# A change to a kernel

A Trainium2 kernel in raw Bass. Each change is traced through the code before it is run; then its result is given, and at the end why.

## The inputs

From the reference program:

~~~python
D_MODEL = 1024
BATCH = 1
SEQ = 256
DEPTH = 2
MIX_WIDTH = D_MODEL
A_HEADS = 8
A_HEAD_DIM = 64
IDX_HEADS = 8
IDX_DIM = 64
TOPK_MAX = 256
Q_BLOCK = 128
B_HEADS = 4
B_KEY_DIM = 64
B_VAL_DIM = 128
GATE_RANK = 16
GATE_TAU = 16.0
CHUNK = 64
D_FF = 2816
N_EXPERTS = 8
TOP_K_EXPERTS = 2
MOE_BLOCK = 256
N_DENSE = (DEPTH + 1) // 2
N_MOE = DEPTH // 2
DN_ALPHA = (2 * DEPTH) ** 0.25
DN_BETA = (8 * DEPTH) ** -0.25
NORM_EPS = 1e-5
A_Q_W = A_HEADS * A_HEAD_DIM
A_K_W = A_HEAD_DIM
A_V_W = A_HEAD_DIM
I_Q_W = IDX_HEADS * IDX_DIM
I_K_W = IDX_DIM
I_W_W = IDX_HEADS
B_Q_W = B_HEADS * B_KEY_DIM
B_K_W = B_HEADS * B_KEY_DIM
B_V_W = B_HEADS * B_VAL_DIM
B_G_W = B_HEADS * B_VAL_DIM
B_A_W = GATE_RANK
SEG_WIDTHS = (A_Q_W, A_K_W, A_V_W, I_Q_W, I_K_W, I_W_W, B_Q_W, B_K_W, B_V_W, B_G_W, B_A_W)
VALUE_SEGS = (2, 8)
PROJ_WIDTH = A_Q_W + A_K_W + A_V_W + I_Q_W + I_K_W + I_W_W + B_Q_W + B_K_W + B_V_W + B_G_W + B_A_W
kernel_name = 'hybrid_dsa_gla_deepnorm_moe'
def setup_inputs(seed: int = 0) -> dict:
    key = jax.random.key(seed)
    ks = jax.random.split(key, 20)
    f32 = jnp.float32
    nrm = lambda k, shape: jax.random.normal(k, shape, f32)
    col_scale = jnp.concatenate([
        jnp.full((w,), DN_BETA if i in VALUE_SEGS else 1.0, f32) for i, w in enumerate(SEG_WIDTHS)])
    return {
        'x': nrm(ks[0], (BATCH, SEQ, D_MODEL)),
        'c': nrm(ks[1], (BATCH, D_MODEL)),
        'w_in': nrm(ks[2], (DEPTH, D_MODEL, PROJ_WIDTH)) * (D_MODEL ** -0.5) * col_scale,
        'w_a2': nrm(ks[3], (DEPTH, GATE_RANK, B_HEADS * B_KEY_DIM)) * (GATE_RANK ** -0.5),
        'b_a': 0.1 * nrm(ks[4], (DEPTH, B_HEADS * B_KEY_DIM)),
        'gla_norm_g': 1.0 + 0.1 * nrm(ks[5], (DEPTH, B_VAL_DIM)),
        'w_out': nrm(ks[6], (DEPTH, MIX_WIDTH, D_MODEL)) * (MIX_WIDTH ** -0.5) * DN_BETA,
        'w_mod': nrm(ks[7], (DEPTH, D_MODEL, 6 * D_MODEL)) * (D_MODEL ** -0.5) * 0.1,
        'b_mod': 0.01 * nrm(ks[8], (DEPTH, 6 * D_MODEL)),
        'ln_g': 1.0 + 0.1 * nrm(ks[9], (DEPTH, 2, D_MODEL)),
        'ln_b': 0.02 * nrm(ks[10], (DEPTH, 2, D_MODEL)),
        'ffn_w_gate': nrm(ks[11], (N_DENSE, D_MODEL, D_FF)) * (D_MODEL ** -0.5),
        'ffn_w_up': nrm(ks[12], (N_DENSE, D_MODEL, D_FF)) * (D_MODEL ** -0.5),
        'ffn_w_down': nrm(ks[13], (N_DENSE, D_FF, D_MODEL)) * (D_FF ** -0.5) * DN_BETA,
        'w_router': nrm(ks[14], (N_MOE, D_MODEL, N_EXPERTS)) * (D_MODEL ** -0.5),
        'b_router': 0.01 * nrm(ks[15], (N_MOE, N_EXPERTS)),
        'moe_w_gate': nrm(ks[16], (N_MOE, N_EXPERTS, D_MODEL, D_FF)) * (D_MODEL ** -0.5),
        'moe_w_up': nrm(ks[17], (N_MOE, N_EXPERTS, D_MODEL, D_FF)) * (D_MODEL ** -0.5),
        'moe_w_down': nrm(ks[18], (N_MOE, N_EXPERTS, D_FF, D_MODEL)) * (D_FF ** -0.5) * DN_BETA,
    }
def setup_inputs(seed=0):
    import zlib
    import numpy as np
    out = dict(_drawn_inputs(seed))
    spreads = {}
    factors = {'b_a': 4.067, 'b_mod': 2.701, 'b_router': 21.744}
    for name, (base, spread) in spreads.items():
        noise = np.random.default_rng([zlib.crc32(name.encode()), seed]).standard_normal(out[name].shape)
        drawn = base * np.exp(spread * noise) if base else spread * noise
        out[name] = __import__('jax').numpy.asarray(drawn.astype(out[name].dtype))
    for name, factor in factors.items():
        out[name] = (out[name] * factor).astype(out[name].dtype)
    return out
~~~

## The kernel

This version passes the check below. Parts that the changes do not touch are left out, as marked.

~~~python
from contextlib import ExitStack
import concourse.bass as bass
from concourse import mybir
F32 = mybir.dt.float32
F32R = mybir.dt.float32r
I32 = mybir.dt.int32
ALU = mybir.AluOpType
ACT = mybir.ActivationFunctionType
AX = mybir.AxisListType
P = 128
D = 1024
KT = D // P
# ... lines 13 to 15 left out
A_HEADS = 8
# ... lines 17 to 38 left out
ALPHA = (2 * DEPTH) ** 0.25
EPS = 1e-5
NEG = -1.0e30
FILL = -1.0e38
TAKEN = -3.0e38
SQ = 64 ** -0.5
BLK = 32
NBLK = P // BLK
AQ, AK, AV, IQ, IK, IW, BQ, BK, BV, BG, BA = 0, 512, 576, 640, 1152, 1216, 1224, 1480, 1736, 2248, 2760
U_BQ, U_BA, U_BK, U_IQ0, U_IQ1, U_KEYS, U_AQ0, U_AQ1, U_BV0, U_BV1, U_BG0, U_BG1 = range(12)
W_IN_UNITS = [(BQ, 256), (BA - RANK, 2 * RANK), (BK, 256), (IQ, 256), (IQ + 256, 256), (IK, 72), (AQ, 256), (AQ + 256, 256),
              (BV, 256), (BV + 256, 256), (BG, 256), (BG + 256, 256)]
NIN = len(W_IN_UNITS)
W_OUT_ORDER = (0, 2, 1, 3)
NU = NIN + len(W_OUT_ORDER)
PLAIN = 2
NSPLIT = NU - PLAIN
KW = 200
MODS = [(0, 2), (0, 3), (0, 4), (1, 0), (1, 1), (1, 3), (1, 4), (0, 5), (1, 2), (1, 5)]
FIRST_MOD = 2
GATES = {2: 0, 9: 1, 10: 2, 11: 3}
MOD_ROWS = [(m + FIRST_MOD, l, a, k) for m, (l, a) in enumerate(MODS) for k in range(KT)]
ROWS_DENSE, ROWS_MIX1 = 24, 64
ROWS_AT_STEP = (0, 5, 5, 5, 5, 4, 4, 4, 4, 4, 0)
MOD_AT_STEP = {3: 5, 5: 6, 6: 7, 8: 8}
FIRST_ROWS = [(1, k) for k in range(4)] + [(a, k + 4 * a) for k in range(4) for a in (1, 0)] + [(0, k) for k in range(4, 8)]
X_AFTER = (9, 11)
# ... lines 66 to 74 stand in the diff
YT_BANK, YT_PAIR = (6, 7, 0, 3), (2, 3, 0, 1)
HEAD_GROUPS = [(0, range(p, 8, 2), 128) for p in range(2)] + [(1, range(g + p, g + p + 4, 2), 256) for g in (0, 4) for p in range(2)]
NG = len(HEAD_GROUPS)
def hybrid_decoder(nc, x, c, w_in, w_a2, b_a, gla_norm_g, w_out, w_mod, b_mod, ln_g, ln_b,
                   ffn_w_gate, ffn_w_up, ffn_w_down, w_router, b_router,
                   moe_w_gate, moe_w_up, moe_w_down, out):
    ctx = ExitStack()
    with ctx:
        top = [16640]
        def place(name, shape, dt=F32, at=None):
            size = 4
            for n in shape[1:]:
                size *= n
            size = (size + 31) // 32 * 32
            if at is None:
                at = top[0]
                top[0] += size
            return nc.alloc_sbuf_tensor_at(name, shape, dt, offset=at)
        def sem(name):
            return ctx.enter_context(nc.semaphore(name))
        x_sb = place("x_sb", [P, TT, D])
        hTH_at = top[0]
        hT_H = place("hT_H", [P, KT, T], F32R)
        hTL_at = top[0]
        hT_L = place("hT_L", [P, KT, T], F32R)
        hfull_at = top[0]
        hfull = place("hfull", [P, KT, T])
        ycat_at = top[0]
# ... lines 103 to 137 left out
        nmax = place("nmax", [P, TT, A_HEADS])
        rsum = place("rsum", [P, TT, A_HEADS])
        rinv = place("rinv", [P, TT, A_HEADS])
# ... lines 141 to 150 left out
        over = top[0]
# ... lines 152 to 160 left out
        d10_H = place("d10_H", [P, 2, D], F32R, at=over - 24 * 1024)
        d10_L = place("d10_L", [P, 2, D], F32R, at=over - 16 * 1024)
        hidT10_H = place("hidT10_H", [P, 2, 2, P], F32R, at=over + 24 * 1024)
        hidT10_L = place("hidT10_L", [P, 2, 2, P], F32R, at=over + 26 * 1024)
# ... lines 165 to 167 left out
        top[0] = over
# ... lines 169 to 187 left out
        dsel1 = place("dsel1", [P, T])
        prob0 = place("prob0", [P, A_HEADS, P])
        prob1 = place("prob1", [P, A_HEADS, T])
        pT0 = place("pT0", [P, 8, P])
        kfac = place("kfac", [P, 2, 2, NBLK, P])
        qfP = place("qfP", [P, 2, 2, T])
        qxP = place("qxP", [P, 2, 2, P])
        kx = place("kx", [P, 2, P])
        at_sb = place("at_sb", [P, 3, 512])
        assert top[0] <= end, (top[0] - end)
        assert end <= 229344, end
        pT1 = place("pT1", [P, 16, P], at=hfull_at)
        top[0] = end
        one_G = place("one_G", [P, TT, SLOTS])
        one_S = place("one_S", [P, T], F32R)
        rank_tab = place("rank_tab", [P, TT, PASSES * NE + 1])
        gate_tab = place("gate_tab", [P, TT, PASSES * NE + 1])
        rt = [place(f"rt{i}", [P, TT, NE]) for i in range(10)]
        v2 = place("v2", [P, 6, TT])
        tick = place("tick", [P, 8])
        npass_f = place("npass_f", [P, 4])
        npass_i = place("npass_i", [P, 2], I32)
        assert top[0] <= 229344, top[0]
        spare_at = top[0]
        mod_first = place("mod_first", [P, KT, 2 * D], at=over)
        top[0] = spare_at
# ... lines 214 to 220 stand in the diff
        u_raw = [place(f"u_raw{i}", [P, KT, UNITC], at=at) for i, at in enumerate(u_at)]
        u_low = [place(f"u_low{i}", [P, KT, UNITC], F32R, at=at) for i, at in enumerate(u_at)]
        u_high = [place(f"u_high{i}", [P, KT, UNITC], F32R, at=at) for i, at in enumerate(uh_at)]
        raw_at = [over + 8192 * i for i in (0, 1, 2, 3, 6, 7, 8, 9, -6, -5, -4, -3, -2, -1)]
        assert over + 80 * 1024 <= end
        raw_w = [place(f"raw_w{i}", [P, 2, WMAX], at=raw_at[i]) for i in range(NRAW)]
        one_P = place("one_P", [P, TT, 2, SLOTS], F32R, at=over + 40 * 1024)
        heT = place("heT", [P, 6, P], at=hidT_at)
        he = place("he", [P, GROUPS, 256], at=hidT_at + 8192)
        xg = place("xg", [P, 2, KT, SLOTS], at=hTH_at)
        y_sum = place("y_sum", [P, D], at=hTL_at)
        last_G = place("last_G", [P, TT, GROUPS, P], at=hTL_at)
        gate3_half = place("gate3_half", [P, 512], at=hTL_at + 4096)
        last_S = place("last_S", [P, GROUPS, T], at=hTH_at)
        y_last = place("y_last", [P, GROUPS, 512], at=hfull_at)
        score, dsel, prob, relu = [score0, score1], [dsel0, dsel1], [prob0, prob1], [relu_a, relu_b]
        xH0 = place("xH0", [P, D], F32R, at=rows_at)
        xH1 = place("xH1", [P, D], F32R, at=over + 32 * 1024)
        xL0 = place("xL0", [P, D], F32R, at=over + 36 * 1024)
        xL1 = place("xL1", [P, D], F32R, at=hfull_at + 4096)
        xH, xL = [xH0, xH1], [xL0, xL1]
        XB, XB_ORDER = ((4, 5), (6, 3)), ((0, 0), (1, 0), (1, 1), (0, 1))
        yH = place("yH", [P, D], F32R, at=hfull_at)
        yL = place("yL", [P, D], F32R, at=spare_at + 4096)
        gate3_row = mod_acc[0]
        bank = [ctx.enter_context(nc.psum_tensor(f"bank{i}", [P, 512], F32)) for i in range(8)]
        s = {}
        for name in """const c_ld x_ld stage_ld stage2_ld small_ld rows_ld wa2_ld pads stageT cols_rd cact mod_sum ik row_rd mod_ps modT x_ln xT_ps hfull hT_H hT_L
            brow_ld gn_ld wH wL proj evac idx_ps relu idxacc dve_chain act_chain pool_chain z_ps az decay
            qe ke kx_e kfac_rd gla_in hfull_a lnm wo at_ps at_sb at_msk o_ps ssq rms lg_ps lg_sb nmax pexp pt_ps pt_sb pv_ps ycat
            yT_ps yT_H yT_L mv rstd x_n g3 stored
# ... lines 252 to 264 left out
        def row_landed(n):
            return 16 + 16 * sum(ROW_BUF[i] == ROW_BUF[n] for i in range(n + 1))
        def row_before(n):
            return max((i for i in range(n) if ROW_BUF[i] == ROW_BUF[n]), default=None)
# ... lines 269 to 277 left out
        def unit_parts(l, u):
            if u >= NIN:
                a = W_OUT_ORDER[u - NIN] * UNITC
# ... lines 281 to 298 left out
            g = FIRST + n
            return pr * landed(g, g + PER_PAIR - NRAW, False) + landed(g % NRAW, g, ends)
        def hidden_place(c, a, b, g):
            if TILES[c] == 8:
                return 2 * g + b, 32 * a
            n = g * 3 + a
            return (2 * (n // 4) + b, 32 * (n % 4)) if n < 8 else (4, 32 * b)
        @block.sync
        def _(sp):
            for i, (a, k) in enumerate(FIRST_ROWS):
                sp.dma_start(mod_first[:, k, a * D:(a + 1) * D], w_mod[0, k * P:(k + 1) * P, a * D:(a + 1) * D]).then_inc(mod_ld[i], 16)
                if i == 0:
                    sp.dma_start(c_col[:], c.rearrange("a (j p) -> p (a j)", p=P), allow_slow_non_contiguous=True).then_inc(s["c_ld"], 16)
                if i in X_AFTER:
                    t = X_AFTER.index(i)
                    sp.dma_start(x_sb[:, t, :], x[0, t * P:(t + 1) * P, :]).then_inc(s["x_ld"], 16)
            def load_mod_rows(*rows):
                for n in rows:
                    m, l, a, k = MOD_ROWS[n]
                    mix = int(n >= ROWS_MIX1)
                    before = row_before(n)
                    if before is not None:
                        sp.wait_ge(s["row_rd"], before + 1)
                    if n == 0:
                        sp.wait_ge(s["mod_ps"], 1)
                    if n in (6, 66):
# ... lines 325 to 332 stand in the diff
                        sp.wait_ge(s["x_ln"], 2)
                    if n == ROWS_MIX1:
                        sp.wait_ge(s["x_ln"], 4)
                    sp.dma_start(mod_row[mix][ROW_BUF[n]][:], w_mod[l, k * P:(k + 1) * P, a * D:(a + 1) * D])\
                        .then_inc(row_ld[ROW_BUF[n]], 16)
            def unit_load(l, u):
                if u >= 4:
                    sp.wait_ge(s["proj"], l * NU + u - 3)
                elif l:
                    if u < 2:
                        sp.wait_ge(s["f_guL"], 2 * (STEPS - 2))
                    elif u == 2:
                        sp.wait_ge(s["f_gu"], 2 * (STEPS - 1))
                    else:
                        sp.wait_ge(s["f_d"], 4 * STEPS)
# ... lines 348 to 355 stand in the diff
                    load_mod_rows(*rows_after_unit[l].get(u, ()))
            mixer_loads(0)
            def dense_gu(q):
                if q == 0:
                    sp.wait_ge(s["yT_L"], 4)
                elif q == 1:
                    sp.wait_ge(s["proj"], NU)
                elif q == 2:
                    sp.wait_ge(s["row_rd"], 22)
                else:
                    sp.wait_ge(s["f_guL"], 2 * (q - 2))
                b = (q + 1) % 2
                f = slice(q * FC, (q + 1) * FC)
                g_in, u_in = gate_up_in(q)
                sp.dma_start(g_in, ffn_w_gate[0, :, f].rearrange("(k p) f -> p k f", p=P)).then_inc(f_ld["g"][2 if q == 2 else b], 16)
                sp.dma_start(u_in, ffn_w_up[0, :, f].rearrange("(k p) f -> p k f", p=P)).then_inc(f_ld["u"][2 if q == 2 else b], 16)
            load_mod_rows(*range(14, ROWS_DENSE))
            dense_gu(0)
            dense_gu(1)
            for q in range(STEPS):
                if 1 <= q < STEPS - 1:
                    dense_gu(q + 1)
                if q >= 2:
                    sp.wait_ge(s["f_dL"], 2 * (q - 1))
                sp.dma_start(raw_d[q % 2][:], ffn_w_down[0, q * FC:(q + 1) * FC, :].rearrange("(k p) f -> p k f", p=P))\
                    .then_inc(f_ld["d"][q % 2], 16)
# ... lines 382 to 385 left out
            sp.wait_ge(s["yT_L"], 8)
# ... lines 387 to 435 left out
        def _(pool):
# ... lines 437 to 471 left out
            def norm_power(ph):
                for t in range(TT):
                    pool.wait_ge(s["mv"], ph * TT + t + 1)
                    link(pool.tensor_scalar(veps[:, t:t + 1], mv[:, t, 1:2], EPS, None, ALU.add))
                    rows = pool.tensor_tensor(rstd[:, t:t + 1], veps[:, t:t + 1], half_neg[:, 0:1], ALU.pow)
# ... lines 477 to 516 left out
        def _(act):
# ... lines 518 to 525 left out
            def conv_unit(l, u):
                act.wait_ge(w_ld[u % 4], unit_landed(l, u))
                if u >= PLAIN + 3:
                    act.wait_ge(s["proj"], l * NU + u - 2)
                elif l:
                    act.wait_ge(s["f_gu"], 2 * (STEPS - 1))
                dst, src = u_high[(u - PLAIN) % 3], u_raw[u % 4]
                if u == U_KEYS:
                    A(dst[:, :, 0:P], src[:, :, 0:P], ACT.Copy).then_inc(s["wH"], 1)
                else:
                    A(dst[:], src[:], ACT.Copy).then_inc(s["wH"], 1)
            def evacuate(l, u):
                b = bank[4 + u % 2]
                act.wait_ge(s["proj"], l * NU + u + 1)
                two = b[:].rearrange("p (a t) -> p a t", a=2)
                if u in (U_IQ0, U_IQ1):
                    v = u - U_IQ0
                    last = A(iqT[:, 2 * v:2 * v + 2, :], two, ACT.Copy, scale=SQ)
                elif u in (U_AQ0, U_AQ1):
                    v = u - U_AQ0
                    last = A(aqT[:, 2 * v:2 * v + 2, :], two, ACT.Copy, scale=SQ)
                elif u == U_KEYS:
                    A(ikP[0:64, 0, :], b[64:128, 0:T], ACT.Copy)
                    A(ikP[64:128, 1, :], b[64:128, 0:T], ACT.Copy)
                    own = b[:, T:T + 144].rearrange("p (t h) -> p t h", t=2)
                    A(iw[:], own[:, :, 0:8], ACT.Copy, scale=8 ** -0.5).then_inc(s["ik"], 1)
                    A(akP[0:64, 0, :], b[0:64, 0:T], ACT.Copy)
                    A(akP[64:128, 1, :], b[0:64, 0:T], ACT.Copy)
                    last = A(av[:], own[:, :, 8:72], ACT.Copy)
                elif u == U_BQ:
                    last = A(bqT[:], two, ACT.Copy, scale=SQ)
                elif u == U_BK:
                    last = A(bkT[:], two, ACT.Copy)
                elif u == U_BA:
                    last = A(baT[:], b[:, 0:T], ACT.Copy)
                elif u in (U_BV0, U_BV1):
                    v = u - U_BV0
                    last = A(bv[:, :, v * 256:v * 256 + 256], two, ACT.Copy)
                else:
                    v = u - U_BG0
                    last = A(sbg[:, :, v * 256:v * 256 + 256], two, ACT.Silu)
                last.then_inc(s["evac"], 1)
# ... lines 568 to 603 left out
            def soft_exp(l, t, heads):
                act.wait_ge(s["nmax"], l * TT + t + 1)
                for h in heads:
                    last = A(prob[t][:, h, :], prob[t][:, h, :], ACT.Exp, bias=nmax[:, t, h:h + 1],
                             accum_out=rsum[:, t, h:h + 1])
                last.then_inc(s["pexp"], 1)
            def prob_copy(l, g):
                act.wait_ge(s["pt_ps"], l * NG + g + 1)
                dst = pT0[:, 4 * g:4 * g + 4, :] if g < 2 else pT1[:, 4 * (g - 2):4 * (g - 2) + 4, :]
                A(dst, bank[PT_BANK[g]][:].rearrange("p (a b) -> p a b", a=4), ACT.Copy).then_inc(s["pt_sb"], 1)
            def mixer(l):
                conv_unit(l, U_BK)
# ... lines 616 to 618 left out
                conv_unit(l, U_IQ0)
                evacuate(l, U_BQ)
                evacuate(l, U_BA)
                conv_unit(l, U_IQ1)
                decay_in(l)
                evacuate(l, U_BK)
                conv_unit(l, U_KEYS)
                decay_out(l)
                evacuate(l, U_IQ0)
                conv_unit(l, U_AQ0)
                decay_keys(l)
                evacuate(l, U_IQ1)
                conv_unit(l, U_AQ1)
                evacuate(l, U_KEYS)
                for k in range(NG):
                    act.wait_ge(s["idx_ps"], l * NG + k + 1)
                    if k >= 2:
                        act.wait_ge(s["idxacc"], l * NG + k - 1)
                    A(relu[k % 2][:], bank[k % 4][:], ACT.Relu).then_inc(s["relu"], 1)
                act.wait_ge(s["at_ps"], 3 * l + 3)
                A(at_sb[:, 2, :], bank[2][:], ACT.Copy).then_inc(s["at_sb"], 1)
                conv_unit(l, U_BV0)
                evacuate(l, U_AQ0)
                conv_unit(l, U_BV1)
                evacuate(l, U_AQ1)
                conv_unit(l, U_BG0)
                soft_exp(l, 0, range(A_HEADS))
                evacuate(l, U_BV0)
                conv_unit(l, U_BG1)
                evacuate(l, U_BV1)
                conv_unit(l, NIN)
# ... lines 650 to 673 stand in the diff
                b = (q + 1) % 2
                if q == 1:
                    act.wait_ge(s["proj"], NU)
                else:
                    act.wait_ge(s["f_gu"], 2 * (q - 1))
                for i, k in enumerate("gu"):
                    act.wait_ge(f_ld[k][2 if q == 2 else b], 16 if q == 2 else 16 * (q // 2 + q % 2))
                    A(gu_H[b][:, :, i * FC:(i + 1) * FC], gate_up_in(q)[i], ACT.Copy).then_inc(s["f_guH"], 1)
            normalise(0)
            high_of_tokens(1)
            def dense_conv_d(q, dst):
                act.wait_ge(f_ld["d"][q % 2], 16 * (q // 2 + 1))
                for j in range(2):
                    if 1 <= q < STEPS - 1:
                        act.wait_ge(s["f_d"], 4 * q)
                    A(dst[:, j, :], raw_d[q % 2][:, j, :], ACT.Copy).then_inc(s["f_dH"], 1)
            def hidden_high(t, b, dst):
                A(dst[:, t], bank[b][:, 0:256].rearrange("p (a t) -> p a t", a=2), ACT.Copy).then_inc(s["f_tH"], 1)
            for q in range(STEPS):
                if q + 1 < STEPS:
                    dense_conv_gu(q + 1)
                act.wait_ge(s["f_gu"], 2 * q + 1)
                if q >= 1:
                    act.wait_ge(s["f_hid"], 2 * q - 1)
                A(silu_g[:, 0, :], bank[0][:, 0:FC], ACT.Silu).then_inc(s["f_silu"], 1)
                if q >= 1:
# ... lines 700 to 796 left out
        def _(pe):
# ... lines 798 to 815 left out
                        kt = 4 * b + i
                        last = nc.tensor.transpose(bank[TOKEN_BANK[ph][t][b]][:, i * P:(i + 1) * P],
                                                   ycat[:, t, kt * P:(kt + 1) * P], ident[:])
                    last.then_inc(s["xT_ps"], 1)
            def token_tile(ph, t, kt):
                if kt < 4:
                    pe.wait_ge(s["hfull"], ph * KT + 4 * t + kt + 1)
                else:
                    pe.wait_ge(s["hfull_a"], (ph - 1) * KT + 4 * t + kt - 3)
            def gate_sum(m, banks):
                for h, b in enumerate(banks):
                    last = mm(bank[b][:], ones[:, 0:P], mod_acc[m % 2][:, h * 512:(h + 1) * 512], start=True, stop=True)
                last.then_inc(s["mod_ps"], 1)
            pe.wait_ge(s["const"], 1)
            pe.wait_ge(s["stage_ld"], 32)
            nc.tensor.transpose(bank[7][:, 0:P], stage[:], ident[:]).then_inc(s["stageT"], 1)
            def sum_chunk(acc, o):
                for k in range(KT):
                    last = mm4(o[:, k:k + 1], acc[:, k * P:(k + 1) * P], ones[:, 0:1], start=True, stop=True)
                return last
            pe.wait_ge(s["mod_sum"], 1)
            sum_chunk(ycat[:, 1, :], bank[6][:, KT:2 * KT])
            pe.wait_ge(s["cols_rd"], 1)
            pe.wait_ge(s["stage2_ld"], 32)
            nc.tensor.transpose(bank[7][:, 0:P], stage2[:], ident[:]).then_inc(s["stageT"], 1)
            pe.wait_ge(s["x_ld"], 32)
# ... lines 842 to 848 stand in the diff
                    if l and u == U_BQ:
                        for t in range(TT):
                            tok = slice(t * P, (t + 1) * P)
                            for ct in range(2):
                                for kt in KT_ORDER:
                                    if ct == 0:
                                        token_tile(2 * l, t, kt)
                                    last = mm(b[:, ct * T + t * P:ct * T + (t + 1) * P], u_raw[u % 4][:, kt, ct * P:(ct + 1) * P],
                                              hfull[:, kt, tok], start=(kt == KT_ORDER[0]), stop=(kt == KT_ORDER[-1]))
                                if t == 0 and ct == 0:
                                    transposed_tile(2 * l, 1)
                    elif u == U_BA:
                        for kt in range(KT):
                            q = kt % 4 * BLK
                            last = mm(b[q:q + BLK, 0:T], u_raw[u % 4][:, kt, 0:BLK], hfull[:, kt, :], start=(kt < 4), stop=(kt >= 4))
                    else:
                        for ct in range(2):
                            for kt in range(KT):
                                if ct == 0:
                                    pe.wait_ge(s["hfull"], kt + 1)
                                last = mm(b[:, ct * T:(ct + 1) * T], u_raw[u % 4][:, kt, ct * P:(ct + 1) * P], hfull[:, kt, :],
                                          start=(kt == 0), stop=(kt == KT - 1))
                    last.then_inc(s["proj"], 1)
                    return
                WH, WL, W = u_high[(u - PLAIN) % 3], u_low[u % 4], u_raw[u % 4]
                pe.wait_ge(s["wL"], l * NSPLIT + u - PLAIN + 1)
                if u == PLAIN:
                    pe.wait_ge(s["hT_L"], 4 * l + 2)
                pe.wait_ge(s["evac"], l * NIN + u - 1)
                if u in (U_BV0, U_BV1, U_BG0, U_BG1):
                    for t in range(TT):
                        tok = slice(t * P, (t + 1) * P)
# ... lines 881 to 886 stand in the diff
                        for kt in range(KT):
                            last = mm3(b[:, ct * T:(ct + 1) * T], WH[:, kt, cc], WL[:, kt, cc],
                                       hT_H[:, kt, :], hT_L[:, kt, :], kt == 0, kt == KT - 1)
                    if u == U_KEYS:
                        for t in range(TT):
                            for kt in range(KT):
                                last = mm4(b[:, T + t * 72:T + (t + 1) * 72], hfull[:, kt, t * P:(t + 1) * P], W[:, kt, P:KW],
                                           start=(kt == 0), stop=(kt == KT - 1))
                last.then_inc(s["proj"], 1)
            def project_out(l, i, kts, tiles=range(TT)):
                u, v = NIN + i, W_OUT_ORDER[i]
                pe.wait_ge(s["wL"], l * NSPLIT + u - PLAIN + 1)
                WH, WL = u_high[(u - PLAIN) % 3], u_low[u % 4]
                for t in tiles:
                    tok, o = slice(t * P, (t + 1) * P), bank[4 + 2 * t + v // 2][:, (v % 2) * 256:(v % 2 + 1) * 256]
                    for kt in kts:
                        last = mm3(o, hT_H[:, kt, tok], hT_L[:, kt, tok], WH[:, kt, :], WL[:, kt, :],
                                   kt == 4, kt == 3)
                if kts[-1] == 3:
                    last.then_inc(s["proj" if t else "wo"], 1)
            def head_products(l, lhsT, rhs, groups, free, signal):
                for k in groups:
                    t, heads, keys = HEAD_GROUPS[k]
                    if k >= 4:
                        pe.wait_ge(s[free], l * NG + k - 2)
                    for i, h in enumerate(heads):
# ... lines 913 to 917 left out
            def prob_transposes(l, g):
                for i in range(4):
                    n = 4 * (g - 2) + i
                    src = prob0[:, 4 * g + i, :] if g < 2 else prob1[:, n // 2, (n % 2) * P:(n % 2 + 1) * P]
                    last = nc.tensor.transpose(bank[PT_BANK[g]][:, i * P:(i + 1) * P], src, ident[:])
                last.then_inc(s["pt_ps"], 1)
# ... lines 924 to 931 left out
            def mixer(l):
                if l:
                    transposed_tile(2 * l, 0)
                project(l, U_BQ)
                project(l, U_BA)
                pe.wait_ge(s["evac"], l * NIN + U_BA + 1)
# ... lines 938 to 941 left out
                for u in (U_BK, U_IQ0, U_IQ1, U_KEYS):
                    project(l, u)
                pe.wait_ge(s["ik"], l + 1)
                head_products(l, iqT, ikP, range(0, NG, 2), "relu", "idx_ps")
                pe.wait_ge(s["gla_in"], l + 1)
                for tb in range(2):
# ... lines 948 to 953 left out
                    last.then_inc(s["at_ps"], 1)
                pe.wait_ge(s["relu"], l * NG + 3)
# ... lines 956 to 958 left out
                last.then_inc(s["at_ps"], 1)
                for u in (U_AQ0, U_AQ1):
                    project(l, u)
                pe.wait_ge(s["evac"], l * NIN + U_AQ1 + 1)
                pe.wait_ge(s["relu"], NG * (l + 1))
                pe.wait_ge(s["at_sb"], l + 1)
                head_products(l, aqT, akP, range(0, 4, 2), "lg_sb", "lg_ps")
                project(l, U_BV0)
                head_products(l, aqT, akP, range(4, NG, 2), "lg_sb", "lg_ps")
                project(l, U_BV1)
                pe.wait_ge(s["pexp"], 3 * l + 1)
                pe.wait_ge(s["at_msk"], 2 * l + 2)
                prob_transposes(l, 0)
                prob_transposes(l, 1)
                project(l, U_BG0)
                pe.wait_ge(s["evac"], l * NIN + U_BV1 + 1)
                pe.wait_ge(s["pt_sb"], l * NG + 2)
                pe.wait_ge(s["at_sb"], l + 1)
                for h in range(B_HEADS):
                    e = slice(h * B_DV, (h + 1) * B_DV)
                    last = mm(bank[6][:, e], at_sb[:, 0, e], bv[:, 0, e], start=True, stop=True)
                last.then_inc(s["o_ps"], 1)
                for h in range(B_HEADS):
                    e = slice(h * B_DV, (h + 1) * B_DV)
                    mm(bank[7][:, e], at_sb[:, 1, e], bv[:, 1, e], start=True, stop=False)
                    last = mm(bank[7][:, e], at_sb[:, 2, e], bv[:, 0, e], start=False, stop=True)
                last.then_inc(s["o_ps"], 1)
                pe.wait_ge(s["lg_sb"], l * NG + 3)
# ... lines 987 to 1002 stand in the diff
                last.then_inc(s["pv_ps"], 1)
                for i in range(4):
# ... lines 1005 to 1016 stand in the diff
                        project_out(l, i, range(0, 4), (t,))
                        if l == 0 and i == 2 + t:
                            m = i + 1
                            pe.wait_ge(s["row_rd"], (m - 1) * KT)
                            sum_chunk(mod_acc[m % 2], bank[3 * t][:, 0:KT]).then_inc(s["mod_ps"], 1)
                        elif l and t and i == 2:
                            pe.wait_ge(s["row_rd"], len(MOD_ROWS))
                            gate_sum(11, (0, 3))
            def gate_up(b, sH, sL, buf):
                for kt in range(KT):
                    last = mm3(b[:], sH(kt), sL(kt), gu_H[buf][:, kt, :], gu_L[buf][:, kt, :], kt == 0, kt == KT - 1)
                return last
            def hidden_transposes(t, b):
                for j in range(2):
                    last = nc.tensor.transpose(b[:, j * P:(j + 1) * P], hid[:, t, j * P:(j + 1) * P], ident[:])
                return last
            def down(t, j, y, first, last_of_all):
                hH, hL, dH, dL = (hidT10_H, hidT10_L, d10_H, d10_L) if last_of_all is not None else (hidT_H, hidT_L, d_H, d_L)
                for h in range(2):
                    cc = slice(h * 512, (h + 1) * 512)
                    last = mm3(y[h][:], hH[:, t, j, :], hL[:, t, j, :], dH[:, j, cc], dL[:, j, cc], first, bool(last_of_all))
                return last
            mixer(0)
            transposed_tile(1, 0)
            ybank = [[bank[2], bank[3]], [bank[5], bank[6]]]
            def gate_up_plain(t):
# ... lines 1043 to 1052 left out
            for q in range(STEPS):
# ... lines 1054 to 1077 left out
                if q < STEPS - 1:
                    pe.wait_ge(s["f_hid"], 2 * q + 1)
                    if q in MOD_AT_STEP:
                        m = MOD_AT_STEP[q]
                        pe.wait_ge(s["row_rd"], (m - 1) * KT)
# ... lines 1083 to 1089 left out
            for t in range(2):
# ... lines 1091 to 1094 left out
                if t == 0:
# ... lines 1096 to 1098 left out
                    pe.wait_ge(s["row_rd"], ROWS_MIX1)
                    gate_sum(9, (0, 1))
# ... lines 1101 to 1264 left out
        def _(dve):
# ... lines 1266 to 1333 left out
            def condition_rows(rows):
                for n in rows:
                    m, l, a, k = MOD_ROWS[n]
                    row, acc = mod_row[int(n >= ROWS_MIX1)][ROW_BUF[n]], mod_acc[m % 2][:]
                    dve.wait_ge(row_ld[ROW_BUF[n]], row_landed(n))
                    if n:
                        dve.wait_ge(s["row_rd"], n)
                    if k == 0:
                        if m >= 4:
                            dve.wait_ge(s["mod_ps"], m - 2)
                        last = V.tensor_scalar(acc, row[:], c_act[:, 0:1], None, ALU.mult)
                    else:
                        last = V.scalar_tensor_tensor(out=acc, in0=row[:], scalar=c_act[:, k:k + 1], in1=acc,
                                                      op0=ALU.mult, op1=ALU.add)
                    last.then_inc(s["row_rd"], 1)
            def low_unit(l, u):
                dve.wait_ge(s["wH"], l * NSPLIT + u - PLAIN + 1)
                H, L, src = u_high[(u - PLAIN) % 3], u_low[u % 4], u_raw[u % 4]
                if u == U_KEYS:
                    V.tensor_tensor(L[:, :, 0:P], src[:, :, 0:P], H[:, :, 0:P].bitcast(F32), ALU.subtract).then_inc(s["wL"], 1)
                else:
                    V.tensor_tensor(L[:], src[:], H[:].bitcast(F32), ALU.subtract).then_inc(s["wL"], 1)
# ... lines 1356 to 1384 left out
            def indexer(l):
                for k, (t, heads, keys) in enumerate(HEAD_GROUPS):
                    dve.wait_ge(s["relu"], l * NG + k + 1)
# ... lines 1388 to 1397 left out
                    dve.wait_ge(s["idxacc"], l * NG + k + 1)
# ... lines 1399 to 1433 left out
            def decay_products(l):
                dve.wait_ge(s["evac"], l * NIN + U_BK + 1)
# ... lines 1436 to 1448 left out
            def logits(l, groups):
                for k in groups:
                    t, heads, keys = HEAD_GROUPS[k]
                    dve.wait_ge(s["lg_ps"], l * NG + k + 1)
# ... lines 1453 to 1456 left out
                    last.then_inc(s["lg_sb"], 1)
                    if k in (1, NG - 1):
                        dve.wait_ge(s["lg_sb"], l * NG + k + 1)
                        V.tensor_reduce(nmax[:, t, :], prob[t][:], AX.X, ALU.max, negate=True).then_inc(s["nmax"], 1)
            def masked(l):
                for tb in range(2):
                    dve.wait_ge(s["at_ps"], 3 * l + tb + 1)
# ... lines 1464 to 1466 left out
            def attended(l, t, b):
                dve.wait_ge(s["pv_ps"], l * TT + t + 1)
                link(V.reciprocal(rinv[:, t, :], rsum[:, t, :]))
                return V.tensor_tensor(ycat[:, t, 0:512].rearrange("p (h e) -> p h e", h=A_HEADS),
                                       bank[b][:].rearrange("p (h e) -> p h e", h=A_HEADS),
                                       rinv[:, t, :].unsqueeze(2).broadcast_to([P, A_HEADS, 64]), ALU.mult)
# ... lines 1473 to 1479 left out
            def mixer(l):
# ... lines 1481 to 1483 left out
                    low_of_tokens(ph)
                low_unit(l, U_BK)
                if l == 0:
                    dve.wait_ge(s["stageT"], 2)
                    link(V.tensor_copy(ln_cols[:], bank[7][:, 0:64]))
                low_unit(l, U_IQ0)
                if l:
                    norm_out(1)
                else:
                    condition_rows(range(0, 2))
                low_unit(l, U_IQ1)
                if l == 0:
                    condition_rows(range(2, 4))
                decay(l)
                decay_keys(l)
                low_unit(l, U_KEYS)
                decay_products(l)
                low_unit(l, U_AQ0)
                low_unit(l, U_AQ1)
                condition_rows(range(64, 66) if l else range(4, 6))
                indexer(l)
                masked(l)
                select(0)
                low_unit(l, U_BV0)
                logits(l, (0, 1))
                low_unit(l, U_BV1)
# ... lines 1510 to 1532 stand in the diff
                low_unit(l, NIN + 3)
                condition_rows(range(76, 80) if l else range(16, 24))
                if l == 0:
                    dve.wait_ge(s["mod_ps"], 3)
                    conditioning(0, 3, bank[0][:, 0:KT]).then_inc(s["modT"], 1)
                def terms(t):
                    for h in range(2):
                        dve.wait_ge(s["proj" if t else "wo"], l * NU + NIN + 3 + h if t else 2 * l + 1 + h)
                        cc = slice(h * 512, (h + 1) * 512)
                        last = V.tensor_tensor(ycat[:, t, cc], bank[4 + 2 * t + h][:], g_row[:, cc], ALU.mult)
                    link(last)
                layer_norm(ph, terms)
            mixer(0)
            def dense_low_gu(q):
                b = (q + 1) % 2
                for i in range(2):
                    cc = slice(i * FC, (i + 1) * FC)
                    dve.wait_ge(s["f_guH"], 2 * q + i - 1)
                    V.tensor_tensor(gu_L[b][:, :, cc], gate_up_in(q)[i], gu_H[b][:, :, cc].bitcast(F32), ALU.subtract)\
                        .then_inc(s["f_guL"], 1)
            def dense_low_d(q, L, H):
                for j in range(2):
                    dve.wait_ge(s["f_dH"], 2 * q + j + 1)
                    V.tensor_tensor(L[:, j, :], raw_d[q % 2][:, j, :], H[:, j, :].bitcast(F32), ALU.subtract)                        .then_inc(s["f_dL"], 1)
            def hidden_low(t, b, L, H):
                V.tensor_tensor(L[:, t], bank[b][:, 0:256].rearrange("p (a t) -> p a t", a=2),
                                H[:, t].bitcast(F32), ALU.subtract).then_inc(s["f_tL"], 1)
            for q in range(STEPS):
# ... lines 1561 to 1579 left out
                condition_rows(step_rows(q))
# ... lines 1581 to 1767 left out
~~~

## The check

Each version is built for the chip and then run in the instruction-level simulator with its race detector on. The run must end, and the outputs must be finite and agree with the reference within bounds. A version can fail by a data race, a semaphore race, a deadlock, NaN or inf, wrong values, a read of memory that it has not written, or a refusal by the build. The simulator fills memory that was never written with NaN and refuses most reads of bytes that still belong to an earlier tile.

## Change 1, to the kernel above

~~~diff
--- before.py
+++ after.py
@@ -66,9 +66,9 @@
 HF0, HF1, YC0, YC1, X0 = range(5)
 NROWBUF = X0 + 8
 HF, YC = [HF0, HF1], [YC0, YC1]
-ROW_BUF = (YC + YC + YC + HF + YC + HF + HF + [X0 + i for i in range(8)] + HF
+ROW_BUF = (YC + YC + YC + HF + YC + [X0 + 2, X0 + 3] + HF + [X0 + i for i in range(8)] + HF
            + (HF + YC) * 10
-           + YC + HF + YC + HF + HF + [X0 + i for i in range(4)] + HF)
+           + YC + HF + YC + [X0 + 4, X0 + 5] + HF + [X0 + i for i in range(4)] + HF)
 PT_BANK = (6, 7, 0, 1, 3, 0)
 TOKEN_BANK = {1: ((1, 2), (4, 5)), 2: ((0, 1), (2, 3)), 3: ((1, 2), (0, 3))}
 KT_ORDER = (4, 5, 6, 7, 0, 1, 2, 3)
@@ -214,7 +214,8 @@
         mod_acc = [place(f"mod_acc{i}", [P, D]) for i in range(2)]
         assert top[0] <= 229344, top[0]
         mod_row = [[place(f"mod_row{l}_{i}", [P, D], at=at) for i, at in enumerate(
-            [hfull_at, hfull_at + 4096, ycat_at, ycat_at + 4096] + [over + (32 if l else 48) * 1024 + 4096 * j for j in range(4 if l else 8)])]
+            [hfull_at, hfull_at + 4096, ycat_at, ycat_at + 4096] + [over + (32 if l else 48) * 1024 + 4096 * j for j in range(4 if l else 8)]
+            + [over + 56 * 1024, over + 60 * 1024] * l)]
             for l in range(DEPTH)]
         u_at = [over - 48 * 1024, over - 40 * 1024, over - 8 * 1024, hidT_at]
         uh_at = [over - 32 * 1024, over - 24 * 1024, over - 16 * 1024]
@@ -325,8 +326,12 @@
                         sp.wait_ge(s["proj"], mix * NU + U_KEYS + 1)
                     if n in (12, 72):
                         sp.wait_ge(s["pv_ps"], 2 * mix + 2)
-                    if n in (14, 74):
-                        sp.wait_ge(s["yT_L"], 4 * mix + 4)
+                    if n in (10, 70):
+                        sp.wait_ge(s["at_ps"], 3 * mix + 3)
+                    if n == 14:
+                        sp.wait_ge(s["pv_ps"], 2)
+                    if n == 74:
+                        sp.wait_ge(s["yT_L"], 8)
                     if n == ROWS_DENSE:
                         sp.wait_ge(s["hT_L"], 4)
                         sp.wait_ge(s["f_gu"], 2)
@@ -348,8 +353,8 @@
                 for src, at in unit_parts(l, u):
                     sp.dma_start(u_raw[u % 4][:, :, at:at + src.shape[-1]], src.rearrange("(k p) f -> p k f", p=P))\
                         .then_inc(w_ld[u % 4], 16)
-            rows_after_unit = ({3: (0, 1), 4: (2, 3), 5: (4, 5), 8: (6, 7), 9: (8, 9), 14: (10, 11), 15: (12, 13)},
-                               {5: (64, 65), 8: (66, 67), 9: (68, 69), 14: (70, 71), 15: (72, 73)})
+            rows_after_unit = ({3: (0, 1), 4: (2, 3), 5: (4, 5), 8: (6, 7), 9: (8, 9, 10, 11), 15: (12, 13)},
+                               {5: (64, 65), 8: (66, 67), 9: (68, 69, 70, 71), 15: (72, 73)})
             def mixer_loads(l):
                 for u in range(NU):
                     unit_load(l, u)
@@ -650,24 +655,25 @@
                 for g in range(2):
                     prob_copy(l, g)
                 evacuate(l, U_BG0)
-                conv_unit(l, NIN + 1)
+                soft_exp(l, 1, range(0, 4))
+                soft_exp(l, 1, range(4, 8))
                 for t in range(TT):
                     act.wait_ge(s["o_ps"], l * TT + t + 1)
                     for h in range(B_HEADS):
                         last = A(relu[t][:, h * B_DV:(h + 1) * B_DV], bank[6 + t][:, h * B_DV:(h + 1) * B_DV], ACT.Square,
                                  accum_out=ssq[:, t, h:h + 1])
                     last.then_inc(s["ssq"], 1)
-                soft_exp(l, 1, range(0, 4))
-                soft_exp(l, 1, range(4, 8))
-                evacuate(l, U_BG1)
-                act.wait_ge(s["row_rd"], 72 if l else 12)
+                conv_unit(l, NIN + 1)
+                act.wait_ge(s["row_rd"], 68 if l else 8)
                 for g in range(2, NG):
                     prob_copy(l, g)
-                conv_unit(l, NIN + 2)
+                evacuate(l, U_BG1)
                 for i, b in enumerate(YT_BANK):
                     act.wait_ge(s["yT_ps"], 4 * l + i + 1)
                     k = 2 * YT_PAIR[i]
                     A(hT_H[:, k:k + 2, :], bank[b][:].rearrange("p (a t) -> p a t", a=2), ACT.Copy).then_inc(s["yT_H"], 1)
+                    if i == 1:
+                        conv_unit(l, NIN + 2)
                 conv_unit(l, NIN + 3)
             mixer(0)
             def dense_conv_gu(q):
@@ -842,7 +848,7 @@
             transposed_tokens(x_sb, "xT_ps")
             pe.wait_ge(s["mod_sum"], 2)
             sum_chunk(ycat[:, 0, :], bank[6][:, 0:KT]).then_inc(s["mod_ps"], 1)
-            def project(l, u):
+            def project(l, u, between=None):
                 b = bank[4 + u % 2]
                 if u < PLAIN:
                     pe.wait_ge(w_ld[u % 4], unit_landed(l, u))
@@ -881,6 +887,8 @@
                         for kt in range(KT):
                             last = mm3(b[:, t * 256:(t + 1) * 256], hT_H[:, kt, tok], hT_L[:, kt, tok],
                                        WH[:, kt, :], WL[:, kt, :], kt == 0, kt == KT - 1)
+                        if t == 0 and between:
+                            between()
                 else:
                     for ct in range(1 if u == U_KEYS else 2):
                         cc = slice(ct * P, (ct + 1) * P)
@@ -987,16 +995,19 @@
                 for h in range(A_HEADS):
                     last = mm4(bank[2][:, h * 64:(h + 1) * 64], pT0[:, h, :], av[:, 0, :], start=True, stop=True)
                 last.then_inc(s["pv_ps"], 1)
-                project(l, U_BG1)
-                pe.wait_ge(s["lg_sb"], l * NG + NG)
-                for g in range(2, NG):
-                    if g % 2 == 0:
-                        pe.wait_ge(s["pexp"], 3 * l + 1 + g // 2)
-                    if g == NG - 1:
-                        pe.wait_ge(s["pt_sb"], l * NG + 3)
-                    prob_transposes(l, g)
-                pe.wait_ge(s["pt_sb"], l * NG + NG)
+                def prob_blocks():
+                    pe.wait_ge(s["lg_sb"], l * NG + NG)
+                    for g in range(2, NG - 1):
+                        if g % 2 == 0:
+                            pe.wait_ge(s["pexp"], 3 * l + 1 + g // 2)
+                        prob_transposes(l, g)
+                project(l, U_BG1, prob_blocks)
+                pe.wait_ge(s["pt_sb"], l * NG + 3)
+                prob_transposes(l, NG - 1)
+                pe.wait_ge(s["pt_sb"], l * NG + NG - 1)
                 for h in range(A_HEADS):
+                    if h == A_HEADS - 2:
+                        pe.wait_ge(s["pt_sb"], l * NG + NG)
                     e = slice(h * 64, (h + 1) * 64)
                     mm4(bank[1][:, e], pT1[:, 2 * h, :], av[:, 0, :], start=True, stop=False)
                     last = mm4(bank[1][:, e], pT1[:, 2 * h + 1, :], av[:, 1, :], start=False, stop=True)
@@ -1005,12 +1016,12 @@
                     if i % 2 == 0:
                         pe.wait_ge(s["ycat"], 2 * l + 1 + i // 2)
                     mixed_transposes(i)
-                pe.wait_ge(s["row_rd"], 72 if l else 8)
-                gate_sum(10 if l else 2, (1, 2))
                 for part in (range(4, 8), range(0, 4)):
                     pe.wait_ge(s["yT_L"], 4 * l + (2 if part[0] else 4))
                     for i in range(2):
                         project_out(l, i, part)
+                pe.wait_ge(s["row_rd"], 72 if l else 8)
+                gate_sum(10 if l else 2, (1, 2))
                 for t in range(TT):
                     for i in (2, 3):
                         project_out(l, i, range(4, 8), (t,))
@@ -1510,23 +1521,26 @@
                 select(1, lambda: low_unit(l, U_BG0))
                 logits(l, range(2, NG))
                 low_unit(l, U_BG1)
-                condition_rows(range(66, 72) if l else range(6, 12))
+                condition_rows(range(66, 68) if l else range(6, 8))
                 low_unit(l, NIN)
                 attended(l, 0, 2)
                 dve.wait_ge(s["gn_ld"], 16 * (l + 1))
                 link(normed(l, 0))
                 link(normed(l, 1))
+                condition_rows(range(68, 70) if l else range(8, 10))
                 dve.wait_ge(s["evac"], l * NIN + NIN)
                 for t in range(TT):
                     last = V.tensor_tensor(ycat[:, t, 512:1024], ycat[:, t, 512:1024], sbg[:, t, :], ALU.mult)
                 last.then_inc(s["ycat"], 1)
-                low_unit(l, NIN + 1)
                 attended(l, 1, 1).then_inc(s["ycat"], 1)
                 for i, b in enumerate(YT_BANK):
                     dve.wait_ge(s["yT_H"], 4 * l + i + 1)
                     k = slice(2 * YT_PAIR[i], 2 * YT_PAIR[i] + 2)
                     V.tensor_tensor(hT_L[:, k, :], bank[b][:].rearrange("p (a t) -> p a t", a=2),
                                     hT_H[:, k, :].bitcast(F32), ALU.subtract).then_inc(s["yT_L"], 1)
+                    if i == 1:
+                        low_unit(l, NIN + 1)
+                condition_rows(range(70, 72) if l else range(10, 12))
                 low_unit(l, NIN + 2)
                 condition_rows(range(72, 76) if l else range(12, 16))
                 gate_apply(10 if l else 2, (1, 2), g_row)
~~~

### Trace

1. Hunks in order.
- `ROW_BUF`: rows 10, 11 move from HF to X0+2, X0+3; rows 70, 71 move to X0+4, X0+5.
- `mod_row`: layer 1 gains two entries at over+56 KiB and over+60 KiB.
- `load_mod_rows`: new wait on `at_ps` for rows 10 and 70; row 14 waits on `pv_ps`; row 74 on `yT_L` 8.
- `rows_after_unit`: rows 10, 11 and 70, 71 are issued after unit 9.
- ACT mixer: `soft_exp(l, 1, ...)`, `conv_unit` and `evacuate` are reordered; the `row_rd` threshold goes from 12/72 to 8/68.
- `project`: gains a callback after token tile 0.
- PE: prob transposes for groups 2 to 4 move inside `project(l, U_BG1)`; `pt_sb` waits are split.
- PE: `gate_sum` moves behind the first `project_out` calls (banks 1, 2).
- DVE: `condition_rows` is split into 6..7, 8..9 and 10..11; `low_unit(l, NIN + 1)` moves into the yT loop.

2. Row table. The new list starts YC, YC, YC, HF, YC, [6, 7], HF, X0..X0+7, HF. Rows 0,1 / 2,3 / 4,5 use YC, rows 6,7 use HF, rows 8,9 use YC, rows 10,11 use buffers 6,7, rows 12,13 use HF, and rows 14..21 use buffers 4..11. The length is still 24. In layer 1, rows 64,65 use YC, 66,67 HF, 68,69 YC, 70,71 buffers 8,9, 72,73 HF, and 74..77 buffers 4..7. `mod_row[1]` has 4+4+2 = 10 entries, so index 9 exists. `mod_row[0]` has 12, and its entries 6 and 7 are over+48K+8K = over+56K and over+60K. `NROWBUF` is 12, which covers all indices.

3. Does the new place for rows 10 and 11 hit live mixer data? The range is over+56K to over+64K, and the guard is `at_ps` 3. The tensors ahead of `dsel1` are left out, so its offset from `over` cannot be formed. The guard fits `kfac`, `qfP` or `qxP`, whose last reader would be the products counted by `at_ps`. Undecided from the printed lines.

4. Can the `at_ps` wait block SP? Row 10 is issued after unit 9, so units 0..9 are already queued. PE reaches the third `at_ps` before `project(l, U_AQ0)`, needing units up to U_KEYS and the relu steps. Units 10 and on are not needed for that. No cycle.

5. ACT before pT1. pT1 lies at `hfull_at` and is 16*128*4 = 8 KiB, the same as HF0 and HF1. The HF rows before it are now 6 and 7, both consumed at `row_rd` 8; in layer 1 rows 66 and 67 give 68. `act.wait_ge(s["row_rd"], 68 if l else 8)` matches. Rows 12 and 72 refill HF only after `pv_ps` 2 or 4. Closed.

6. PE order in BG1. U_BG1 is unit 11, bank 5. The callback uses PT_BANK 0, 1, 3 for groups 2, 3, 4, so the banks are disjoint from 5. The callback runs after tile 0's group has ended. Its waits are `lg_sb` NG, `pexp` 3l+2 at g=2 and 3l+3 at g=4. ACT now issues both `soft_exp` calls before the `o_ps` work, and they need only `nmax`. Group 5 reuses bank 0 and waits for `pt_sb` 3, the copy of group 2. Heads 0..5 use pT1 blocks 0..11, which are groups 2..4 (`pt_sb` 5); heads 6 and 7 wait for `pt_sb` 6. Closed.

7. Does the yT interleave deadlock? ACT does yT_H 1, 2, then `conv_unit(l, NIN + 2)`, which waits for `proj` l*NU+12, given by BG1. DVE does yT_L 1, 2, then `low_unit(l, NIN + 1)`, whose wH came from the conv issued before the prob copies. PE needs that wL at `project_out` i=1, after `yT_L` 2. Nothing there waits on later work of the same queue. `gate_sum` for layer 0 waits for `row_rd` 8, and `gate_apply` stands later on DVE. Closed.

8. DVE and the YC rows. Old order: `condition_rows(range(6, 12))`, `low_unit(l, NIN)`, `attended(l, 0, 2)`. New order: `condition_rows(range(6, 8))`, `low_unit`, `attended(l, 0, 2)`, two `normed` calls, then `condition_rows(range(8, 10))`. Is anything written where rows 8 and 9 sit?
- Row 8: ROW_BUF = YC0 = 2, `mod_row[0][2]` at `ycat_at`, 4096 bytes.
- Row 9: YC1 = 3, at `ycat_at + 4096`.
- `attended(l, 0, 2)` writes `ycat[:, t, 0:512]` with t=0, the first 2048 bytes of the `ycat` tile for which `ycat_at = top[0]` was taken. The placement line itself is left out, but the name is recorded just before it and the old order (all YC rows consumed first) agrees.

So attended's output and row 8 share bytes 0..2047 of `ycat_at`.

9. Is the row 8 DMA ordered with that DVE write? SP waits only for `row_rd` 5 (`row_before(8)` = 4) and issues behind unit 9. Its completion increments `row_ld[YC0]`; the count for row 8 is 16+16*4 = 80 (rows 0, 2, 4 and 8, plus the constant 16). The only printed mixer wait for it is `dve.wait_ge(row_ld[ROW_BUF[n]], row_landed(n))` inside `condition_rows`, now behind `attended`. `attended` waits for `pv_ps` 1. The PE chain to that point takes `pt_sb`, `o_ps` operands, `evac` and wL; none names row 8's own count. The weights of unit 10 or 11 are queued on SP behind row 8, but the Trainium skill states that completion is not FIFO per issuing engine and only the full semaphore count means landed. Thus the DMA write and DVE write to the same SBUF bytes have no wait on row 8's own count between them.

10. What follows in values? If row 8 landed first, attended destroys its first 512 columns, and `condition_rows` n=8 reads attention output as `w_mod` data into `mod_acc[1]`, the accumulator of m=3. If it landed later, it destroys head outputs in `ycat`. Either way the result is wrong. Layer 1 repeats this with rows 68 and 69.

11. Could the row in YC1 be safe? `attended(l, 1, 1)` comes after rows 8, 9, so the 0:512 half of t=1 is safe. The final gating multiplies `ycat[:, t, 512:1024]` in place for both t, so the halves must be filled earlier; `normed`'s body is left out, but it runs before rows 8 and 9 are read. This is a second likely clash on row 9, not needed for the finding.

12. Weighing. Rows 10 and 11 were moved correctly out of pT1's range, but the split left rows 8 and 9 in `ycat` while their reader went behind the first `ycat` writer. The clash on these bytes is present on every schedule, and the race detector meets it at `attended(0, 0, 2)` against the row 8 DMA, before any output is compared. Wrong values would be the second symptom. The forecast is a data race in SBUF.

Verdict before the run: it fails with a data race (chance of passing: 4 in 100).

### Result

The version read memory that it had not written, or went out of bounds.

~~~text
RuntimeError: Attempt to read data for sbuf tensor mod_row0_2_163 (id: 120) accessed memory that's potentially conflicting with
  - ycat_53 (line 92, 
~~~

## Trying a fix

Step 8 found this fault. The refused tile `mod_row0_2_163` is `mod_row[0][2]`, the YC0 buffer of row 8, and `ycat_53` is the tile written over it by `attended(0, 0, 2)`. The message is cut after line 92, a number printed with `ycat_53`. Rows 8, 9, 68 and 69 must be read before `attended`.

~~~diff
--- before.py
+++ after.py
@@ -1524,9 +1524,9 @@
                 condition_rows(range(66, 68) if l else range(6, 8))
                 low_unit(l, NIN)
+                condition_rows(range(68, 70) if l else range(8, 10))
                 attended(l, 0, 2)
                 dve.wait_ge(s["gn_ld"], 16 * (l + 1))
                 link(normed(l, 0))
                 link(normed(l, 1))
-                condition_rows(range(68, 70) if l else range(8, 10))
                 dve.wait_ge(s["evac"], l * NIN + NIN)
                 for t in range(TT):
~~~

Each row read waits for its own DMA's full count, and now both reads precede the first new `ycat` write in both layers. Rows 6 and 7 still release the ACT wait, and no wait or count changes. Rows 8 and 9 need only loads issued behind unit 9, so no cycle appears. The open risk is the placement of rows 10, 11, 70, 71 and 14 over tensors whose lines are left out, a second fault that the first may hide. Chance of passing: 77 in 100.

The patched version passed the check.

The run confirms that the patch passes the check; the patched version was not run on a chip. It cures the fault: both rows' landing waits and reads now precede `attended`. It gives up their placement behind the `normed` calls, but keeps the split. "Rows 8, 9, 68 and 69 must be read before `attended`" is too wide: `attended(l, 0, 2)` writes only token tile 0, so the printed lines require it of rows 8 and 68.

## Why change 1 failed

The check's stated rule decides: it refuses most reads of bytes that belong to another tile by then, this one included. The kernel before the change read rows 8 and 9 in `range(6, 12)`, and 68 and 69 in `range(66, 72)`, ahead of `attended`.

A chip would be harmed too. By the code, row 8 has `k == 0`, so its `tensor_scalar` would start the first 512 columns of `mod_acc[1]` from attention output taken as `w_mod` data, if the DMA had landed before `attended`.

The trace in hindsight. Steps 8 and 10 found the overlap and the late read, but step 12 ranked the symptoms wrongly: "the race detector meets it at `attended(0, 0, 2)` against the row 8 DMA". Step 10 already had `condition_rows` n=8 reading attention output, yet it called the effect only wrong values. The check's text says that most reads of bytes belonging to an earlier tile are refused, and that fits this read directly.

Step 9 found no printed wait on row 8's own semaphore between row 8's landing and `attended`. The failing run reported no race before the refused read, so step 12's forecast of the detector did not hold in it. The refusal suggests that the row had landed before the `ycat` write: a later landing would likely have returned the bytes to `mod_row[0][2]`.

Step 11's second suspicion, row 9 against `normed`, is likely, because YC1 is `ycat[:, 1, :]`, but it rests on a left-out body and the failing run did not reach it. In the patched version row 9 is read before the `normed` calls as well. Step 3 left the new place of rows 10 and 11 undecided; the patched version passed with it unchanged.

To carry over. When a change splits or delays the reads of rows staged in another tensor's bytes, place every row's landing and its read before the next write, by any engine, that touches those bytes. If the late read uses the staging name, weigh the checker's refusal of that read alongside a race with the DMA.
